# A change to a kernel

A Trainium2 kernel in raw Bass. Each change is traced through the code before it is run; then its result is given, and at the end why.

## The inputs

From the reference program:

~~~python
D_MODEL = 1024
BATCH = 1
SEQ = 512
DEPTH = 2
N_GROUPS = 4
GROUP_WIDTH = D_MODEL // N_GROUPS
D_MIX = N_GROUPS * GROUP_WIDTH
HEAD_DIM = 64
CHUNK = 64
EPS = 1e-6
MASK_VALUE = -1e30
MIN_POS = 1e-30
HA = GROUP_WIDTH // HEAD_DIM
DK_A = HEAD_DIM
DV_A = HEAD_DIM
HB = GROUP_WIDTH // HEAD_DIM
DK_B = HEAD_DIM // 2
DV_B = HEAD_DIM
GLA_GATE_RANK = 16
GLA_GATE_NORMALIZER = 16.0
HC = GROUP_WIDTH // HEAD_DIM
MLA_Q_RANK = 256
MLA_KV_RANK = 128
MLA_NOPE = 64
MLA_ROPE = 32
MLA_V = HEAD_DIM
ROPE_THETA = 10000.0
Q_BLOCK = 128
HD = GROUP_WIDTH // HEAD_DIM
DK_D = HEAD_DIM
DV_D = HEAD_DIM
GDN_CONV = 4
D_FF = 2816
FFN_CONV = 3
IN_SPLITS = (
    HA * DK_A, HA * DK_A, HA * DV_A, HA * DV_A,
    HB * DK_B, HB * DK_B, HB * DV_B, GLA_GATE_RANK, HB * DV_B,
    MLA_Q_RANK, MLA_KV_RANK, MLA_ROPE,
    HD * DK_D, HD * DK_D, HD * DV_D, HD, HD, HD * DV_D,
)
D_IN = sum(IN_SPLITS)
N_A_LAYERS = DEPTH // 2
N_B_LAYERS = DEPTH - N_A_LAYERS
MAIN_W = (3 * D_MODEL) // 4
def setup_inputs(seed=0):
    out = dict(first_inputs(seed))
    for name, value in second_inputs(seed + 1).items():
        if name != "x":
            out[name + "_2"] = value
    return out
def setup_inputs(seed=0):
    import zlib
    import numpy as np
    out = dict(_drawn_inputs(seed))
    spreads = {}
    factors = {'mla_q_norm_g': 2.733,
     'mem_2': 2.969,
     'a_norm_2': 8.0,
     'a_q_norm_2': 8.0,
     'a_k_norm_2': 8.0,
     'a_lambda_q1_2': 8.0,
     'a_lambda_k1_2': 6.183,
     'a_lambda_k2_2': 5.481,
     'a_subln_2': 8.0,
     'kv_norm_2': 8.0,
     'b_norm_2': 8.0,
     'mem_norm_2': 8.0,
     'mem_w_kv_2': 2.918,
     'mem_q_norm_2': 8.0,
     'mem_k_norm_2': 8.0}
    for name, (base, spread) in spreads.items():
        noise = np.random.default_rng([zlib.crc32(name.encode()), seed]).standard_normal(out[name].shape)
        drawn = base * np.exp(spread * noise) if base else spread * noise
        out[name] = jnp.asarray(drawn.astype(out[name].dtype))
    for name, factor in factors.items():
        out[name] = (out[name] * factor).astype(out[name].dtype)
    return out
~~~

## The kernel

This version passes the check below. Parts that the changes do not touch are left out, as marked.

~~~python
import numpy as np
import concourse.bass as bass
from concourse import mybir
from contextlib import ExitStack
F32 = mybir.dt.float32
F32R = mybir.dt.float32r
ACT = mybir.ActivationFunctionType
ALU = mybir.AluOpType
AX = mybir.AxisListType
P = 128
S = 512
D = 1024
KD = D // P
TT = S // P
# ... lines 15 to 27 left out
class Plan:
    def __init__(self):
        self.blocks = []
        self.units = []
        self.first = {}
    def unit(self, name, source, nk, pieces, rows=P, width=1):
        start = len(self.blocks)
        for k in range(nk):
            for w in range(width):
                mine = [(max(o - w * P, 0), c + max(w * P - o, 0), min(o + n, (w + 1) * P) - max(o, w * P))
                        for o, c, n in pieces if o < (w + 1) * P and o + n > w * P]
                self.blocks.append((source, k * P, rows, mine))
        self.first[name] = len(self.units)
        self.units.append((name, start, nk * width))
        return start
    def again(self, name):
        _, start, n = self.units[-1]
        self.first[name] = len(self.units)
        self.units.append((name, start, n))
# ... lines 47 to 50 left out
        return max(i for i, (_, s, n) in enumerate(self.units)
                   if s < (slot + 1) * SLOT_BLOCKS and s + n > slot * SLOT_BLOCKS)
def cols(c, n=P):
    return [(0, c, n)]
# ... lines 55 to 61 left out
def layer_plan():
# ... lines 63 to 92 left out
    for j in range(NFF):
        p.unit(f"gate{j}", "ffn_w_gate", KD, cols(P * j))
        p.unit(f"up{j}", "ffn_w_up", KD, cols(P * j))
    for i in range(KD):
        p.unit(f"down{i}", "ffn_w_down", NFF, cols(P * i))
    return p
MAIN = 768
GATE = 8
def late_plan(kind):
    p = Plan()
    qk = (("q", "w_in", 0), ("k", "w_in", MAIN)) if kind == "diff" else (("k", "w_kv", 0), ("q", "w_in", 0))
# ... lines 104 to 112 stand in the diff
        if kind == "stick" and n == "k":
            values()
    for i in range(2):
        p.unit(f"qm{i}", "w_in", KD, cols(qm + P * i))
    for i in range(2):
        p.unit(f"mk{i}", "mem_w_kv", KD, cols(P * i))
    p.unit("mv", "mem_w_kv", KD, [(0, 256, 256)], width=2)
    for i in range(GATE):
        p.unit(f"g{i}", "w_in", KD, cols(qm + 256 + P * i))
    if kind == "diff":
        values()
    for i in range(KD):
        p.unit(f"out{i}", "w_out", KD, cols(P * i))
# ... lines 126 to 128 left out
    for b, block in enumerate(plan.blocks):
# ... lines 130 to 235 left out
    for n, src in (("pre_mix", "pre_mix_g"), ("post_mix", "post_mix_g"), ("pre_ffn", "pre_ffn_g"),
                   ("post_ffn", "post_ffn_g"), ("mq_g", "mla_q_norm_g"), ("mkv_g", "mla_kv_norm_g"),
                   ("gk_b", "gla_b_gk")):
        put(n, by_tile(a[src][l]))
    for n, src in (("hgrn_g", "hgrn_norm_g"), ("gla_g", "gla_norm_g"), ("gdn_g", "gdn_norm_g")):
# ... lines 241 to 246 left out
class Order:
    def __init__(self, eng, sem):
        self.eng, self.sem, self.count = eng, sem, {}
    def __call__(self, ins, sem=None):
        sem = sem or self.sem
        ins.then_inc(sem, 1)
        self.count[sem.num] = self.count.get(sem.num, 0) + 1
        self.eng.wait_ge(sem, self.count[sem.num])
    def tell(self, sem):
        self.eng.sem_inc(sem, 1)
        self.count[sem.num] = self.count.get(sem.num, 0) + 1
class Chain:
# ... lines 259 to 264 left out
    def __call__(self, ins, sem=None):
        sem = sem or self.order.sem
        ins.then_inc(sem, 1)
        count = self.order.count
        count[sem.num] = count.get(sem.num, 0) + 1
# ... lines 270 to 274 left out
class Banks:
    def __init__(self, banks, ready, used):
        self.banks, self.ready, self.used = banks, ready, used
        self.filled = self.taken = 0
    def fill(self, pe):
        n, self.filled = self.filled, self.filled + 1
        if n >= len(self.banks):
            pe.wait_ge(self.used, n - len(self.banks) + 1)
        return self.banks[n % len(self.banks)]
# ... lines 284 to 286 left out
    def take(self, eng):
        n, self.taken = self.taken, self.taken + 1
        eng.wait_ge(self.ready, n + 1)
        return self.banks[n % len(self.banks)]
class Chip:
# ... lines 292 to 298 left out
    def __init__(self, nc, ctx):
# ... lines 300 to 315 left out
        self.arena = sb("arena", ARENA * S)
        self.stat = sb("stat", 64)
        self.banks = ctx.enter_context(nc.psum_tensor("banks", [P, 8 * 512], F32))
# ... lines 319 to 326 left out
    def h(self, k):
        return self.hT[:, k * S:(k + 1) * S]
    def o(self, k):
        return self.oT[:, k * S:(k + 1) * S]
    def t(self, i, n=1):
        return self.arena[:, i * S:(i + n) * S]
# ... lines 333 to 338 left out
    def c(self, name):
        o, w = CONST[name]
        return self.const[:, o:o + w]
    def s(self, name, i=0, n=1):
        o, _ = SMALL[name] if name in SMALL else SMALL2[name]
        return self.small[:, o + i:o + i + n]
    def start(self):
        self.dense = Banks(self.psum[0:2], self.sem("dense_ready"), self.sem("dense_used"))
        self.T = Banks(self.psum[2:4], self.sem("t_ready"), self.sem("t_used"))
# ... lines 348 to 351 left out
    def sem(self, name):
        return self.flags[name]
# ... lines 354 to 360 left out
class Stream:
    def __init__(self, chip, plan, slot_of):
        self.chip, self.plan, self.slot_of = chip, plan, slot_of
        self.free_after = {i + RING: plan.last_unit_of(i) for i in range(plan.slots - RING)}
    def block(self, b, n=1):
        at = (b // SLOT_BLOCKS % RING * SLOT_BLOCKS + b % SLOT_BLOCKS) * P
        return self.chip.ring[:, at:at + n * P]
# ... lines 368 to 375 left out
    def next_loads(self, sp, split):
        for b in range(RING):
# ... lines 378 to 380 left out
            sp.dma_start(self.chip.ring[:, at:at + SLOT_BLOCKS * P], self.slot_of(self.plan.slots + b)).then_inc(
# ... lines 382 to 385 left out
    def loads(self, sp, u0, u1, split=None):
# ... lines 387 to 391 left out
                        sp.wait_ge(self.chip.sem("dense_ready"), split.before)
                else:
                    sp.wait_ge(self.chip.sem("dense_ready"), self.free_after[i] - u0 + 1)
# ... lines 395 to 399 left out
    def units(self, *names):
        return self.plan.first[names[0]], self.plan.first[names[-1]] + 1
SPLIT_BLOCKS = 4
class Split:
    def __init__(self, chip, stream, u0, u1, tiles, before=0):
        self.chip, self.stream, self.tiles, self.before = chip, stream, tiles, before
        units = stream.plan.units
# ... lines 407 to 429 left out
    def scalar(self, act, u):
        for c in self.until(self.hi_made, u):
            b, n = self.chunks[c]
            self.stream.arrived(act, b)
            if c >= len(self.tiles):
                _, sem, count = self.used[c - len(self.tiles)]
                act.wait_ge(self.chip.sem(sem), count)
            hi = self.tiles[c % len(self.tiles)][0][:, 0:n * P]
            act.activation(hi, self.stream.block(b, n), ACT.Copy).then_inc(self.chip.sem("hi_ready"), 1)
            self.hi_made = c + 1
    def vector(self, vec, u):
        for c in self.until(self.lo_made, u):
            b, n = self.chunks[c]
            hi, lo = self.tiles[c % len(self.tiles)]
            vec.wait_ge(self.chip.sem("hi_ready"), c + 1)
            vec.tensor_tensor(lo[:, 0:n * P], self.stream.block(b, n), hi[:, 0:n * P].bitcast(F32),
                              ALU.subtract).then_inc(self.chip.sem("lo_ready"), 1)
            self.lo_made = c + 1
    def block(self, pe, b, n=1):
        c, i = self.chunk_of[b]
        if i == 0:
            pe.wait_ge(self.chip.sem("lo_ready"), c + 1)
        return [t[:, i * P:(i + n) * P] for t in self.tiles[c % len(self.tiles)]]
    def done(self, ins, b):
        c, i = self.chunk_of[b]
        if i == self.chunks[c][1] - 1 and self.used[c][1] == "part_used":
            ins.then_inc(self.chip.sem("part_used"), 1)
# ... lines 457 to 462 left out
    vec.tensor_tensor(lo, src, hi.bitcast(F32), ALU.subtract).then_inc(chip.sem("x_lo"), 1)
def split_product(chip, pe, split, u, rhs, each=None):
    _, b0, nk = split.stream.plan.units[u]
    bank = chip.dense.fill(pe)
    for k in range(nk):
        if each:
            each(k)
        w_hi, w_lo = split.block(pe, b0 + k)
        hi, lo = rhs(k)
        out = bank[:, 0:hi.shape[1]]
        pe.matmul(out, w_hi, hi, start=k == 0, stop=False)
        pe.matmul(out, w_hi, lo, start=False, stop=False)
        ins = pe.matmul(out, w_lo, hi, start=False, stop=k == nk - 1)
        if k < nk - 1:
            split.done(ins, b0 + k)
    ins.then_inc(chip.sem("dense_ready"), 1)
def product_steps(chip, pe, stream, u, rhs, m=P, each=None):
    _, b0, nk = stream.plan.units[u]
    bank = chip.dense.fill(pe)
# ... lines 482 to 487 left out
        ins = pe.matmul(bank[0:m, 0:r.shape[1]], stream.block(b0 + k)[0:r.shape[0], 0:m], r, start=k == 0, stop=k == nk - 1)
        if k == nk - 1:
            ins.then_inc(chip.sem("dense_ready"), 1)
        yield k
def product(*args, **more):
    for _ in product_steps(*args, **more):
        pass
def dense_evac(chip, act, ops):
    bank = chip.dense.take(act)
    for i, (func, scale, dst, rows) in enumerate(ops):
        ins = act.activation(dst, bank[rows, :], func, scale=scale)
        if i == len(ops) - 1:
            ins.then_inc(chip.sem("dense_used"), 1)
class Meanwhile:
    def __init__(self, chip, stream, u0, u1, evac, rhs):
        self.chip, self.stream, self.u0, self.u1, self.evac, self.rhs = chip, stream, u0, u1, evac, rhs
# ... lines 504 to 521 left out
    def scalar(self, act, n=99):
        for u in range(self.emptied, min(self.emptied + n, self.u1)):
            dense_evac(self.chip, act, self.evac[u - self.u0])
            self.emptied = u + 1
ALL = slice(0, P)
# ... lines 527 to 532 left out
def norm_sum(chip, pe, i, sq, width=S):
    if i and i % KD == 0:
        pe.wait_ge(chip.sem("rstd_ready"), i // KD)
# ... lines 536 to 538 left out
def norm_rstd(chip, act, order, n, r, count=KD, size=D, width=S):
    act.wait_ge(chip.sem("sums_ready"), (n + 1) * count)
    order(act.activation(r, chip.psum[NORM_BANK][:, 0:width], ACT.Ln, bias=chip.c("eps"), scale=1.0 / size))
    order(act.activation(r, r, ACT.Exp, scale=-0.5), chip.sem("rstd_ready"))
def rstd(chip, act, order, dst, bank, size, done, bias="eps"):
    order(act.activation(dst, bank, ACT.Ln, bias=chip.c(bias)[0:dst.shape[0]], scale=1.0 / size), chip.sem("t_used"))
    order(act.activation(dst, dst, ACT.Exp, scale=-0.5), done)
X_RSTD = 43
MISC, DR, DC, DZ, DZS = 0, 1, 7, 13, 15
# ... lines 548 to 551 left out
def input_stage(chip, stream, small_dram):
    nc = chip.nc
    chip.start()
    u0, u1 = stream.units("misc", "dz1")
# ... lines 556 to 559 left out
    hi, lo = chip.o_r, lambda k: chip.t_r(DZS + 2 + k)
    split = Split(chip, stream, u0 + 1, u1, pairs_of(chip.t_r, DZS + 2 + KD, 4), before=1)
    with nc.Block() as block:
# ... lines 563 to 589 left out
        def _(pe):
            product(chip, pe, stream, u0, chip.h, m=96, each=lambda k: pe.wait_ge(chip.sem("h_ready"), k + 1))
            for u in range(u0 + 1, u1):
                split_product(chip, pe, split, u, lambda k: (hi(k), lo(k)),
                              each=(lambda k: pe.wait_ge(chip.sem("x_lo"), k + 1)) if u == u0 + 1 else None)
# ... lines 595 to 602 left out
def delta_stage(chip, stream):
    nc = chip.nc
    chip.start()
    u0, u1 = stream.units("aq0", "ag1")
# ... lines 607 to 643 left out
    with nc.Block() as block:
# ... lines 645 to 656 left out
            ins.then_inc(chip.sem("t_ready"), 1)
# ... lines 658 to 667 left out
                ins.then_inc(chip.sem("t_ready"), 1)
# ... lines 669 to 674 left out
                ins.then_inc(chip.sem("t_ready"), 1)
# ... lines 676 to 680 left out
                ins.then_inc(chip.sem("t_ready"), 1)
# ... lines 682 to 711 left out
                    ins.then_inc(chip.sem("t_ready"), 1)
# ... lines 713 to 750 left out
                    ins.then_inc(chip.sem("t_ready"), 1)
# ... lines 752 to 786 left out
        def _(act):
# ... lines 788 to 790 left out
                act.activation(raw[i], cv[i], ACT.Sigmoid).then_inc(chip.sem("sig_ready"), 1)
# ... lines 792 to 795 left out
                rstd(chip, act, a, rn[i], chip.T.take(act), 1.0, chip.sem("rstd_ready"))
            bank = chip.T.take(act)
            a(act.activation(TINY[:, 0:32], bank[:, 0:32], ACT.Copy), chip.sem("t_used"))
# ... lines 799 to 807 left out
            a(act.activation(CUMS, bank[:, 0:32], ACT.Copy), chip.sem("t_used"))
# ... lines 809 to 814 left out
                a(act.activation(dst, bank.rearrange("p (t h d) -> p t h d", t=TT, h=2), ACT.Copy), chip.sem("t_used"))
            a.tell(chip.sem("tok_ready"))
            for ht in range(2):
                a(act.activation(EB[ht], chip.T.take(act), ACT.Exp), chip.sem("t_used"))
            a.tell(chip.sem("eb_ready"))
            for ht in range(2):
                a(act.activation(kbT[ht], chip.T.take(act), ACT.Copy), chip.sem("t_used"))
            a.tell(chip.sem("kbt_ready"))
            def empty(dst, done):
                a(act.activation(dst, chip.T.take(act).rearrange("p (o d) -> p o d", o=4), ACT.Copy), chip.sem("t_used"))
                a.tell(chip.sem(done))
# ... lines 826 to 842 left out
                    a(act.activation(UW[2 * p + i], chip.T.take(act), ACT.Copy), chip.sem("t_used"))
# ... lines 844 to 851 left out
                rstd(chip, act, a, rn[ht], chip.T.take(act), 64.0, chip.sem("rstd_ready"))
        @block.vector
        def _(vec):
# ... lines 855 to 864 left out
                vec.wait_ge(chip.sem("sig_ready"), i + 1)
# ... lines 866 to 871 left out
                vec.wait_ge(chip.sem("rstd_ready"), i + 1)
# ... lines 873 to 888 left out
            flat = lambda ap: ap.rearrange("p t h d -> p (t h) d")
# ... lines 890 to 924 left out
                    v(tt(w.XT, w.NT, bcast(chip.c("ident"), 4), ALU.add), chip.sem("x16_ready"))
# ... lines 926 to 955 left out
                vec.wait_ge(chip.sem("rstd_ready"), 5 + ht)
# ... lines 957 to 959 left out
def gla_stage(chip, stream, group, names, evac, work):
    nc = chip.nc
    chip.start()
    u0, u1 = stream.units(*names)
# ... lines 964 to 991 left out
    VT, LFT = 0, nj
    E_EARLY, KDT, E_LATE, UPD = nj + 1, nj + 5, nj + 6, nj + 10
# ... lines 994 to 1001 left out
    with nc.Block() as block:
# ... lines 1003 to 1006 left out
        def _(pe):
# ... lines 1008 to 1013 left out
                ins.then_inc(chip.sem("t_ready"), 1)
# ... lines 1015 to 1029 left out
            def decays(half):
                for quad in range(2):
                    banks = [chip.T.fill(pe), chip.T.fill(pe)]
# ... lines 1033 to 1041 left out
                                    ins.then_inc(chip.sem("t_ready"), 1)
# ... lines 1043 to 1049 left out
            ins.then_inc(chip.sem("t_ready"), 1)
            meanwhile.tensor(pe, blocks=2)
            pe.wait_ge(chip.sem("t_used"), LFT + 1)
# ... lines 1053 to 1058 left out
            ins.then_inc(chip.sem("t_ready"), 1)
# ... lines 1060 to 1063 left out
            pe.wait_ge(chip.sem("t_used"), KDT + 1)
            banks = [chip.T.fill(pe), chip.T.fill(pe)]
# ... lines 1066 to 1073 left out
                            ins.then_inc(chip.sem("t_ready"), 1)
                        if h == nh - 1 and c == NCH - 2:
                            ins.then_inc(chip.sem("t_ready"), 1)
# ... lines 1077 to 1128 left out
                act.activation(V_TOK[:, :, 2 * j:2 * j + 2, :], bank, ACT.Copy).then_inc(chip.sem("t_used"), 1)
# ... lines 1130 to 1137 left out
                                       scale=1.0 if hgrn else 1.0 / 16.0).then_inc(chip.sem("t_used"), 1)
# ... lines 1139 to 1151 left out
        def _(vec):
            v = Order(vec, chip.sem("vec_step"))
            tt, stt, ts = vec.tensor_tensor, vec.scalar_tensor_tensor, vec.tensor_scalar
            free, cut = Chain(v), Chain(v)
# ... lines 1156 to 1205 left out
            banks = [chip.T.full(vec, UPD), chip.T.full(vec, UPD + 1)]
# ... lines 1207 to 1283 left out
    def scalar(self, act, a, meanwhile=None):
        chip, n = self.chip, len(self.units)
        front, back = Chain(a), Chain(a)
        for i in range(n + self.lag + 2):
            if meanwhile and i % 2 == 0:
                meanwhile.scalar(act, 1)
            alternate(self.exponentials(act, front, i) if i < n else iter(()), self.rest_scalar(act, back, i))
        front.turn()
        back.turn()
# ... lines 1293 to 1314 left out
    def vector(self, vec, v, meanwhile=None):
        n = len(self.units)
        front, back = Chain(v), Chain(v)
        for i in range(n + self.lag):
            if meanwhile and i % 2 == 0:
                meanwhile.vector(vec, 1)
            alternate(self.maxima(vec, front, i) if i < n else iter(()), self.weights(vec, back, i - self.lag) if i >= self.lag else iter(()))
        front.turn()
        back.turn()
# ... lines 1324 to 1363 left out
def latent_stage(chip, stream):
# ... lines 1365 to 1387 left out
    with nc.Block() as block:
# ... lines 1389 to 1392 left out
        def _(pe):
            for i in range(3):
# ... lines 1395 to 1398 left out
                if i > 0:
                    ins.then_inc(chip.sem("t_ready"), 1)
            for h in range(4):
                product(chip, pe, stream, uq + h, lambda k: cq[k], m=96, each=lambda k: pe.wait_ge(chip.sem("q_ready"), k + 1))
# ... lines 1403 to 1405 left out
            b0 = stream.plan.units[uq + 8][1]
            stream.arrived(pe, b0)
            for half in range(2):
# ... lines 1409 to 1412 left out
                ins.then_inc(chip.sem("dense_ready"), 1)
            for i, x in enumerate(QH + KH[0:1]):
                pe.wait_ge(chip.sem("rope_ready"), i + 1)
                pe.matmul(chip.V.fill(pe)[0:96, :], chip.c("ropem")[0:96, 0:96], x[0:96, :], start=True, stop=True).then_inc(chip.sem("v_ready"), 1)
# ... lines 1417 to 1420 left out
        def _(act):
# ... lines 1422 to 1427 left out
            for h in range(4):
                a(act.activation(QH[h][0:96, :], chip.dense.take(act)[0:96, :], ACT.Copy), chip.sem("dense_used"))
                a.tell(chip.sem("rope_ready"))
            for h in range(4):
                a(act.activation(KH[h][0:64, :], chip.dense.take(act)[0:64, :], ACT.Copy), chip.sem("dense_used"))
# ... lines 1433 to 1435 left out
            for half in range(2):
                bank = chip.dense.take(act).rearrange("p (t h d) -> p t h d", t=2, h=4)
                a(act.activation(V_TOK[:, 2 * half:2 * half + 2, :, :], bank, ACT.Copy), chip.sem("dense_used"))
# ... lines 1439 to 1441 left out
        def _(pool):
            p = Order(pool, chip.sem("pool_step"))
            for k, part in enumerate(PART):
                pool.wait_ge(chip.sem("dense_used"), 10 + k + 1)
                p(pool.tensor_tensor(chip.h(k), chip.h(k), part, ALU.add))
        @block.vector
        def _(vec):
# ... lines 1449 to 1462 left out
            vec.wait_ge(chip.sem("dense_used"), 10)
# ... lines 1464 to 1476 left out
def out_stage(chip, stream):
# ... lines 1478 to 1481 left out
    with nc.Block() as block:
# ... lines 1483 to 1494 left out
        def _(act):
            a = Order(act, chip.sem("act_step"))
            act.preload_act_table_set(EXP_LN)
            for k in range(KD):
                act.wait_ge(chip.sem("dense_used"), k + 1)
# ... lines 1500 to 1506 left out
        def _(vec):
            v = Order(vec, chip.sem("vec_step"))
            for k in range(KD):
                v(vec.tensor_tensor(chip.h(k), chip.h(k), chip.dense.take(vec), ALU.add), chip.sem("dense_used"))
# ... lines 1511 to 1513 left out
def glu_stage(chip, stream):
# ... lines 1515 to 1523 left out
    with nc.Block() as block:
# ... lines 1525 to 1529 left out
        def _(pe):
            for u in range(u0, down):
                split_product(chip, pe, split, u, lambda k: (chip.o_r(k), chip.h_r(k)),
                              each=(lambda k: pe.wait_ge(chip.sem("x_lo"), k + 1)) if u == u0 else None)
            for u in range(down, u1):
                split_product(chip, pe, split, u, lambda k: (chip.t_r(HI + k), chip.t_r(LO + k)),
                              each=(lambda k: pe.wait_ge(chip.sem("x_lo"), KD + k + 1)) if u == down else None)
# ... lines 1537 to 1541 left out
        def _(act):
# ... lines 1543 to 1548 left out
            for j in range(NFF + 2):
                if j < NFF:
# ... lines 1551 to 1554 left out
                    a(act.activation(gate[j % 2], chip.dense.take(act), ACT.Copy), chip.sem("dense_used"))
                    a.tell(chip.sem("gate_ready"))
                    split.scalar(act, u0 + 2 * j + 1)
                    a(act.activation(up[j % 2], chip.dense.take(act), ACT.Copy), chip.sem("dense_used"))
# ... lines 1559 to 1566 left out
            for k in range(KD):
# ... lines 1568 to 1570 left out
                act.activation(chip.h(k), bank, ACT.Copy).then_inc(chip.sem("dense_used"), 1)
# ... lines 1572 to 1577 left out
        def _(vec):
# ... lines 1579 to 1588 left out
            for j in range(NFF + 2):
                if j < NFF:
# ... lines 1591 to 1593 left out
                    vec.wait_ge(chip.sem("gate_ready"), j + 1)
# ... lines 1595 to 1607 left out
            vec.wait_ge(chip.sem("dense_used"), 2 * NFF + KD)
            residual(chip, vec, v, chip.h, lambda k: chip.s("post_ffn", k), r, None, chip.sem("res_ready"))
    chip.finish(chip.w_loaded)
LQ, LK, LV, LQM, LG8, LSIG, LKM, LVM, LMEM, LCOS, LSIN, LSPLIT = 0, 6, 12, 18, 20, 28, 30, 31, 32, 36, 37, 46
# ... lines 1612 to 1620 left out
def parts_of_h(chip, kind, which):
    if kind == "diff":
        return lambda k: (chip.o_r(k), chip.h_r(k))
# ... lines 1624 to 1632 stand in the diff
    diff = kind == "diff"
    u0, u1 = stream.units("q0" if diff else "k0", "mv")
    mem = lambda k: chip.t(LMEM, 4)[:, MEM * k:MEM * (k + 1)]
    KM = chip.t(LKM).rearrange("p (i m) -> p i m", i=2)
    VM = chip.t(LVM).rearrange("p (i c) -> p i c", i=2)
    VT = chip.t(LV, 6).rearrange("p (t c) -> p t c", t=TT)
    h_kv, h_b = parts_of_h(chip, kind, "kv"), parts_of_h(chip, kind, "b")
    cut = u1 - 3
    if diff:
        tiles = pairs_of(chip.t_r, LSPLIT, 4)
# ... lines 1643 to 1650 stand in the diff
    r, rm = chip.t(X_RSTD), chip.t(work + 2)[:, 0:MEM]
    POS, ANG, TURN, COSA = (chip.t(i) for i in (work + 3, work + 4, work + 6, work + 7))
    PROD = chip.t(LG8)[:, 0:128]
    operands = [(dst(k), parts(k)) for (_, dst), parts in zip(gains, (h_kv, h_b)) for k in range(KD)]
    name = lambda u: stream.plan.units[u][0]
    with nc.Block() as block:
        @block.sync
        def _(sp):
            sp.dma_start(chip.t(LMEM, 4), mem_dram).then_inc(chip.sem("mem_ready"), 16)
            if diff:
                sp.dma_start(chip.small[:, 0:SMALL2_COLS], small_dram).then_inc(chip.sem("small_in"), 16)
                sp.dma_start(POS.bitcast(mybir.dt.int32), pos_dram).then_inc(chip.sem("x_in"), 16)
# ... lines 1663 to 1675 stand in the diff
            for u in range(cut, u1):
                n = name(u)
                if n[:2] == "mk":
                    product(chip, pe, stream, u, mem, each=lambda k: pe.wait_ge(chip.sem("q_ready"), k + 1))
                else:
                    b0 = stream.plan.units[u][1]
                    bank = chip.dense.fill(pe)
                    for i in range(2):
                        for k in range(KD):
                            if (b0 + 2 * k) % SLOT_BLOCKS == 0 or k == 0:
                                stream.arrived(pe, b0 + 2 * k)
                            ins = pe.matmul(bank[:, 256 * i:256 * i + 256], mem(k)[:, i * P:(i + 1) * P], stream.block(b0 + 2 * k, 2),
                                            start=k == 0, stop=k == KD - 1)
                    ins.then_inc(chip.sem("dense_ready"), 1)
        @block.scalar
        def _(act):
            a = Order(act, chip.sem("act_step"))
            act.preload_act_table_set(EXP_LN)
            def round_operand(i):
                x, (hi, _) = operands[i]
                act.wait_ge(chip.sem("h_ready"), i + 1)
                hi_part(chip, act, i, x, hi)
            for i in range(KD):
                round_operand(i)
                if i == 0:
                    split.scalar(act, u0 - 1)
            later = list(range(KD, len(operands)))
# ... lines 1703 to 1710 stand in the diff
                    act.activation(KM[:, int(n[2]), :], bank[:, 0:MEM], ACT.Copy).then_inc(chip.sem("dense_used"), 1)
                elif n == "mv":
# ... lines 1713 to 1724 stand in the diff
                        if k >= 4:
                            act.wait_ge(chip.sem("sums_ready"), k - 3)
                        act.activation(sq[k % 4], mem(k), ACT.Square).then_inc(chip.sem("sq_ready"), 1)
                if j == MEM_AT + KD // 2 + 1:
                    norm_rstd(chip, act, a, 0, rm, width=MEM)
            if diff:
                act.wait_ge(chip.sem("tab_ready"), 1)
                a(act.activation(chip.t(LSIN), ANG, ACT.Sin))
                a(act.activation(chip.t(LCOS), COSA, ACT.Sin))
# ... lines 1734 to 1736 left out
        def _(vec):
# ... lines 1738 to 1777 left out
            def rest(i):
                x, (hi, lo) = operands[i]
                lo_part(chip, vec, i, x, hi, lo)
            for i in range(KD):
                normalise(i)
                if i == 1:
                    split.vector(vec, u0 - 1)
                if i >= 1:
# ... lines 1786 to 1795 stand in the diff
                next(walk, None)
                if j == MEM_AT + KD // 2 + 1:
                    vec.wait_ge(chip.sem("rstd_ready"), 1)
# ... lines 1799 to 1802 left out
            if diff:
                vec.wait_ge(chip.sem("soft_ready"), 1)
                v(tt(chip.stat[:, 42:43], chip.stat[:, 40:41], chip.stat[:, 41:42], ALU.subtract))
# ... lines 1806 to 1831 stand in the diff
    def on(self, **does):
        self.does, self.next = does, 0
        return self
    def walk(self, name, n):
        for job in self.jobs[self.next:self.next + n]:
            self.does[name](job)
# ... lines 1838 to 1840 left out
    def scalar(self, act, n):
        self.walk("scalar", n)
    def vector(self, vec, n):
        self.walk("vector", n)
    def rest(self):
        left, self.next = self.jobs[self.next:], 0
        return left
def late_prepare_stage(chip, stream, kind, layer, work):
# ... lines 1849 to 1855 stand in the diff
        items += [(chip.t(LQ + i), chip.s("q_g")) for i in range(6)] + [(chip.t(LK + i), chip.s("k_g")) for i in range(6)]
    sq, r = [chip.t(work), chip.t(work + 1)], [chip.t(work + 2), chip.t(work + 3)]
    TMP = chip.t(work + 4)
    sig = [chip.t(LSIG), chip.t(LSIG + 1)]
    n = len(items)
    name = lambda u: stream.plan.units[u][0]
    h = parts_of_h(chip, kind, "b")
    if diff:
        tiles = pairs_of(chip.t_r, LSPLIT, 4)
# ... lines 1865 to 1871 stand in the diff
    with nc.Block() as block:
        @block.sync
        def _(sp):
# ... lines 1875 to 1885 stand in the diff
                    pe.wait_ge(chip.sem("sq_ready"), i + 1)
# ... lines 1887 to 1892 stand in the diff
                    pe.matmul(chip.V.fill(pe), chip.c("ropep"), x, start=True, stop=True).then_inc(chip.sem("v_ready"), 1)
            if attn:
                pe.wait_ge(chip.sem("kn_ready"), n)
                attn.tensor(pe, later.on(tensor=make))
            for job in later.rest():
                make(job)
# ... lines 1899 to 1917 stand in the diff
            for i in range(n):
                if i >= 2:
                    act.wait_ge(chip.sem("kn_ready"), i - 1)
                rstd(chip, act, a, r[i % 2], chip.T.take(act), 64.0, chip.sem("rstd_ready"))
                if i + 1 < n:
# ... lines 1923 to 1928 stand in the diff
                attn.scalar(act, a, later.on(scalar=empty))
            for job in later.rest():
                empty(job)
        @block.vector
# ... lines 1933 to 1942 stand in the diff
            split.vector(vec, u0 - 1)
            for i in range(n + 1):
                if i < n:
# ... lines 1946 to 1948 left out
                    if i < len(jobs):
                        follow(jobs[i])
                if i >= 4:
                    x, _ = items[i - 1]
                    bank = chip.V.take(vec)
                    v(tt(TMP, bank, chip.t(LSIN), ALU.mult), chip.sem("v_used"))
# ... lines 1955 to 1975 left out
def diff_stage(chip, work):
    nc = chip.nc
    chip.start()
    VT = chip.t(LV, 6).rearrange("p (t c) -> p t c", t=TT)
# ... lines 1980 to 2005 left out
def stick_stage(chip, work):
    nc = chip.nc
    chip.start()
    VT = chip.t(LV, 6).rearrange("p (t c) -> p t c", t=TT)
# ... lines 2010 to 2017 left out
    with nc.Block() as block:
        @block.tensor
        def _(pe):
            banks = {}
# ... lines 2022 to 2070 left out
        def _(act):
            act.preload_act_table_set(EXP_LN)
            act.activation(IDENT, chip.c("ident"), ACT.Copy).then_inc(chip.sem("hi_ready"), 1)
            act.activation(MASK, chip.c("sbmask"), ACT.Copy).then_inc(chip.sem("hi_ready"), 1)
            for s in range(n + 2):
# ... lines 2076 to 2081 left out
                if 1 <= s <= n:
# ... lines 2083 to 2091 left out
                    act.activation(A[u % 2][:, :, 0:wide], Z.banks[u % 3][:, :, 0:wide], ACT.Exp).then_inc(chip.sem("a_ready"), 1)
# ... lines 2093 to 2096 left out
        def _(vec):
# ... lines 2098 to 2106 left out
            def softplus(s):
# ... lines 2108 to 2111 left out
                tt(L[s % 3][:, :, 0:wide], Z.banks[s % 3][:, :, 0:wide], TMP[s % 2][:, :, 0:wide], ALU.max).then_inc(chip.sem("l_ready"), 1)
# ... lines 2113 to 2129 left out
def late_out_stage(chip, stream, kind, work, out):
    nc = chip.nc
    chip.start()
    diff = kind == "diff"
# ... lines 2134 to 2138 left out
    hi, lo = (lambda k: chip.t_r(k)), (lambda k: chip.t_r(KD + k))
    split = Split(chip, stream, u0, u1, pairs_of(chip.t_r, LSPLIT, 4))
    with nc.Block() as block:
# ... lines 2142 to 2152 left out
        def _(pe):
            for h in range(nn):
                pe.wait_ge(chip.sem("sq_ready"), h + 1)
                pe.matmul(chip.T.fill(pe), chip.c("ones"), sq[h], start=True, stop=True).then_inc(chip.sem("t_ready"), 1)
            for u in range(u0, u1):
                split_product(chip, pe, split, u, lambda k: (hi(k), lo(k)),
                              each=(lambda k: pe.wait_ge(chip.sem("x_lo"), k + 1)) if u == u0 else None)
                if diff and u >= u0 + 2:
                    pe.wait_ge(chip.sem("gate_ready"), u - u0 - 1)
                    pe.matmul(chip.psum[NORM_BANK], chip.c("ones"), xsq[(u - u0) % 2], start=u == u0 + 2, stop=False).then_inc(
                        chip.sem("sums_ready"), 1)
            if diff:
                for k in range(KD - 2, KD):
                    pe.wait_ge(chip.sem("gate_ready"), k + 1)
# ... lines 2167 to 2169 left out
        def _(act):
# ... lines 2171 to 2183 left out
            def square(k):
# ... lines 2185 to 2187 left out
                act.activation(xsq[k % 2], chip.x(k), ACT.Square).then_inc(chip.sem("gate_ready"), 1)
            for k in range(KD):
                split.scalar(act, u0 + k)
                bank = chip.dense.take(act)
                a(act.activation(chip.h(k), bank, ACT.Copy), chip.sem("dense_used"))
# ... lines 2193 to 2200 left out
        def _(vec):
            v = Order(vec, chip.sem("vec_step"))
            tt, stt = vec.tensor_tensor, vec.scalar_tensor_tensor
            for h in range(KD + 1):
                if h < KD:
                    x = chip.h(h) if diff or h < 6 else chip.t(LMEM + h - 6)
                    if h < nn:
                        vec.wait_ge(chip.sem("rstd_ready"), h + 1)
                        v(stt(x, x, chip.s("subln"), r[h % 2], ALU.mult, ALU.mult), chip.sem("kn_ready"))
                        v(stt(chip.o(h), x, 1.0 - LAMBDA_INIT, chip.t(LG8 + h), ALU.mult, ALU.mult), chip.sem("prod_ready"))
                    else:
                        v(tt(chip.o(h), x, chip.t(LG8 + h), ALU.mult), chip.sem("prod_ready"))
# ... lines 2213 to 2223 left out
def late_layer(chip, kind, layer, small_dram, pos_dram, mem_dram, w_dram, first_slot, out=None):
    plan = late_plan(kind)
# ... lines 2226 to 2235 left out
def setup_stage(chip, stream, const_dram, x_dram, lb_dram):
# ... lines 2237 to 2241 left out
    with nc.Block() as block:
        @block.sync
        def _(sp):
            half = KD // 2 * S
# ... lines 2246 to 2298 left out
def hybrid_network(nc, a_const, a_x, a_lb, a_small1, a_w, a_small2, a_pos, a_mem, out):
    plan = layer_plan()
# ... lines 2301 to 2325 left out
def arrays_for(a):
    plan = layer_plan()
# ... lines 2328 to 2330 left out
    for kind, l in (("diff", 0), ("stick", 1)):
        src = {"mem_w_kv": a["mem_w_kv_2"][l], "w_kv": a["w_kv_shared_2"]}
# ... lines 2333 to 2354 left out
~~~

## The check

Each version is built for the chip and then run in the instruction-level simulator with its race detector on. The run must end, and the outputs must be finite and agree with the reference within bounds. A version can fail by a data race, a semaphore race, a deadlock, NaN or inf, wrong values, a read of memory that it has not written, or a refusal by the build. The simulator fills memory that was never written with NaN and refuses most reads of bytes that still belong to an earlier tile.

## Change 1, to the kernel above

~~~diff
--- before.py
+++ after.py
@@ -104,9 +104,8 @@
     v = ("w_in", 2 * MAIN) if kind == "diff" else ("w_kv", MAIN)
     qm = 3 * MAIN if kind == "diff" else MAIN
     def values():
-        for i in range(3):
-            p.unit(f"v{i}", v[0], KD, [(0, v[1] + 256 * i, 256)], width=2)
-            p.again(f"v{i}b")
+        for i in range(6):
+            p.unit(f"v{i}", v[0], KD, cols(v[1] + P * i))
     for n, source, c in qk:
         for i in range(6):
             p.unit(f"{n}{i}", source, KD, cols(c + P * i))
@@ -1624,9 +1623,6 @@
     if which == "kv":
         return lambda k: (chip.t_r(LG8 + k), chip.h_r(k))
     return lambda k: (chip.t_r(LSPLIT + k), chip.o_r(k))
-def jobs_of(stream, u0, u1):
-    name = lambda u: stream.plan.units[u][0]
-    return [[u, u + 1] if name(u)[0] == "v" else [u] for u in range(u0, u1) if name(u)[-1] != "b"]
 def late_project_stage(chip, stream, kind, layer, small_dram, pos_dram, mem_dram, work):
     nc = chip.nc
     chip.start()
@@ -1643,8 +1639,8 @@
     else:
         tiles = [(chip.t_r(i), chip.t_r(i + 1)) for i in (LSPLIT + 8, LSIG, work + 3, work + 6)]
     split = Split(chip, stream, u0, cut, tiles)
-    jobs = jobs_of(stream, u0, cut)
-    job_of = {job[-1]: j for j, job in enumerate(jobs)}
+    jobs = list(range(u0, cut))
+    flat = value_tiles(chip, kind)
     MEM_AT = 2
     gains = [("a_norm", chip.h)] if diff else [("kv_norm", chip.h), ("b_norm", chip.o)]
     sq = [chip.t(work + i // 2)[:, MEM * (i % 2):MEM * (i % 2 + 1)] for i in range(4)]
@@ -1663,13 +1659,12 @@
             stream.loads(sp, u0, u1, split)
         @block.tensor
         def _(pe):
-            for j, job in enumerate(jobs):
-                n = name(job[0])
-                if n[0] == "v":
-                    token_major(chip, pe, split, job[0], h_kv)
-                else:
-                    src, base = (h_kv, 0) if diff or n[0] == "k" else (h_b, KD)
-                    split_product(chip, pe, split, job[0], src, each=lambda k: pe.wait_ge(chip.sem("x_lo"), base + k + 1))
+            for j, u in enumerate(jobs):
+                n = name(u)
+                src, base = (h_kv, 0) if diff or n[0] in "kv" else (h_b, KD)
+                split_product(chip, pe, split, u, src, each=lambda k: pe.wait_ge(chip.sem("x_lo"), base + k + 1))
+                if j and name(u - 1)[0] == "v":
+                    turn_values(chip, pe, flat, int(name(u - 1)[1]), u - u0)
                 if MEM_AT < j <= MEM_AT + KD // 2:
                     for k in range(2 * (j - MEM_AT - 1), 2 * (j - MEM_AT)):
                         norm_sum(chip, pe, k, sq, MEM)
@@ -1703,8 +1698,8 @@
             for u in range(u0, u1):
                 n = name(u)
                 if u < cut:
-                    split.scalar(act, u + 1 if n[0] == "v" else u)
-                    if later and n[-1] != "b":
+                    split.scalar(act, u)
+                    if later:
                         round_operand(later.pop(0))
                 if n[:2] == "mk":
                     bank = chip.dense.take(act)
@@ -1713,12 +1708,14 @@
                     bank = chip.dense.take(act).rearrange("p (i c) -> p i c", i=2)
                     act.activation(VM, bank, ACT.Copy).then_inc(chip.sem("dense_used"), 1)
                 elif n[0] == "v":
-                    empty_values(chip, act, VT, n)
+                    dense_evac(chip, act, [(ACT.Copy, 1.0, flat[int(n[1]) % 2], ALL)])
                 else:
                     base = LQM if n[:2] == "qm" else LQ if n[0] == "q" else LK
                     scale = HEAD ** -0.5 if not diff and n[0] == "q" and n[:2] != "qm" else 1.0
                     dense_evac(chip, act, [(ACT.Copy, scale, chip.t(base + int(n[-1])), ALL)])
-                j = job_of.get(u, -1)
+                if u0 < u < cut and name(u - 1)[0] == "v":
+                    empty_values(chip, act, VT, int(name(u - 1)[1]))
+                j = u - u0 if u < cut else -1
                 if MEM_AT <= j < MEM_AT + KD // 2:
                     act.wait_ge(chip.sem("mem_ready"), 16)
                     for k in range(2 * (j - MEM_AT), 2 * (j - MEM_AT) + 2):
@@ -1786,10 +1783,10 @@
                     rest(i - 1)
             rest(KD - 1)
             later = list(range(KD, len(operands)))
-            for j, job in enumerate(jobs):
+            for j, u in enumerate(jobs):
                 if later:
                     normalise(later[0])
-                split.vector(vec, job[-1])
+                split.vector(vec, u)
                 if later:
                     rest(later.pop(0))
                 next(walk, None)
@@ -1806,26 +1803,17 @@
                 v(ts(chip.stat[:, 42:43], chip.stat[:, 42:43], LAMBDA_INIT, None, ALU.add))
     chip.finish()
 LAMBDA_INIT = 0.8 - 0.6 * float(np.exp(-0.3 * 0))
-def token_major(chip, pe, split, u, h):
-    b0, _ = split.stream.plan.units[u][1:]
-    banks = [chip.dense.fill(pe), chip.dense.fill(pe)]
-    for k in range(KD):
-        w_hi, w_lo = split.block(pe, b0 + 2 * k, 2)
-        hi, lo = h(k)
-        for t in range(TT):
-            out = banks[t // 2][:, 256 * (t % 2):256 * (t % 2) + 256]
-            mine = slice(t * P, (t + 1) * P)
-            pe.matmul(out, hi[:, mine], w_hi, start=k == 0 and t % 2 == 0, stop=False)
-            pe.matmul(out, hi[:, mine], w_lo, start=False, stop=False)
-            ins = pe.matmul(out, lo[:, mine], w_hi, start=False, stop=k == KD - 1 and t % 2 == 1)
-            if k == KD - 1 and t % 2:
-                ins.then_inc(chip.sem("dense_ready"), 1)
-        if k < KD - 1:
-            split.done(ins, b0 + 2 * k + 1)
-def empty_values(chip, act, VT, name):
-    i, half = int(name[1]), name[-1] == "b"
-    bank = chip.dense.take(act).rearrange("p (t c) -> p t c", t=2)
-    act.activation(VT[:, 2 * half:2 * half + 2, 256 * i:256 * i + 256], bank, ACT.Copy).then_inc(chip.sem("dense_used"), 1)
+def value_tiles(chip, kind):
+    return [chip.t(i) for i in ((LMEM, LMEM + 1) if kind == "diff" else (LCOS, LSIN))]
+def turn_values(chip, pe, tiles, i, evacuated):
+    bank = chip.T.fill(pe)
+    pe.wait_ge(chip.sem("dense_used"), evacuated)
+    for t in range(TT):
+        ins = pe.transpose(bank[:, t * P:(t + 1) * P], tiles[i % 2][:, t * P:(t + 1) * P], chip.c("ident"))
+    ins.then_inc(chip.sem("t_ready"), 1)
+def empty_values(chip, act, VT, i):
+    bank = chip.T.take(act).rearrange("p (t c) -> p t c", t=TT)
+    act.activation(VT[:, :, i * P:(i + 1) * P], bank, ACT.Copy).then_inc(chip.sem("t_used"), 1)
 class Later:
     def __init__(self, jobs):
         self.jobs, self.next = jobs, 0
@@ -1849,7 +1837,7 @@
     nc = chip.nc
     chip.start()
     diff = kind == "diff"
-    u0, u1 = stream.units("g0", "v2b" if diff else f"g{GATE - 1}")
+    u0, u1 = stream.units("g0", "v5" if diff else f"g{GATE - 1}")
     VT = chip.t(LV, 6).rearrange("p (t c) -> p t c", t=TT)
     items = [(chip.t(LKM), chip.s("mem_k", layer))] + [(chip.t(LQM + i), chip.s("mem_q", layer)) for i in range(2)]
     if diff:
@@ -1865,7 +1853,8 @@
     else:
         tiles = pairs_of(chip.h_r, 0, 4)
     split = Split(chip, stream, u0, u1, tiles)
-    jobs = jobs_of(stream, u0, u1)
+    jobs = list(range(u0, u1))
+    flat = value_tiles(chip, kind)
     SIG_AFTER = GATE // 2
     attn = None if diff else Attention(chip, memory_units(chip, lambda i: chip.t(LMEM + i)), chip.psum[4:6], work + 2, chip.stat)
     later = Later(jobs[n + 1:])
@@ -1875,11 +1864,8 @@
             stream.loads(sp, u0, u1, split)
         @block.tensor
         def _(pe):
-            def make(job):
-                if name(job[0])[0] == "v":
-                    token_major(chip, pe, split, job[0], h)
-                else:
-                    split_product(chip, pe, split, job[0], h)
+            def make(u):
+                split_product(chip, pe, split, u, h)
             for i in range(n + 1):
                 if i < n:
                     bank = chip.T.fill(pe)
@@ -1887,6 +1873,8 @@
                     pe.matmul(bank, chip.c("blk64"), sq[i % 2], start=True, stop=True).then_inc(chip.sem("t_ready"), 1)
                 if i < len(jobs):
                     make(jobs[i])
+                if 0 < i <= len(jobs) and name(jobs[i - 1])[0] == "v":
+                    turn_values(chip, pe, flat, int(name(jobs[i - 1])[1]), i)
                 if i >= 4:
                     x, _ = items[i - 1]
                     pe.wait_ge(chip.sem("kn_ready"), i)
@@ -1899,19 +1887,22 @@
         @block.scalar
         def _(act):
             a = Order(act, chip.sem("act_step"))
-            def empty(job):
-                split.scalar(act, job[-1])
-                for u in job:
-                    if name(u)[0] == "v":
-                        empty_values(chip, act, VT, name(u))
-                        continue
-                    dense_evac(chip, act, [(ACT.Copy, 1.0, chip.t(LG8 + u - u0), ALL)])
-                    if (u - u0) % SIG_AFTER == SIG_AFTER - 1:
-                        act.wait_ge(chip.sem("dense_used"), u - u0 + 1)
-                        for j in range(u - u0 - SIG_AFTER + 1, u - u0 + 1):
-                            if j >= 2:
-                                act.wait_ge(chip.sem("gate_ready"), j - 1)
-                            a(act.activation(sig[j % 2], chip.t(LG8 + j), ACT.Sigmoid), chip.sem("sig_ready"))
+            def empty(u):
+                split.scalar(act, u)
+                n = name(u)
+                if n[0] == "v":
+                    dense_evac(chip, act, [(ACT.Copy, 1.0, flat[int(n[1]) % 2], ALL)])
+                    return
+                dense_evac(chip, act, [(ACT.Copy, 1.0, chip.t(LG8 + u - u0), ALL)])
+                if (u - u0) % SIG_AFTER == SIG_AFTER - 1:
+                    act.wait_ge(chip.sem("dense_used"), u - u0 + 1)
+                    for j in range(u - u0 - SIG_AFTER + 1, u - u0 + 1):
+                        if j >= 2:
+                            act.wait_ge(chip.sem("gate_ready"), j - 1)
+                        a(act.activation(sig[j % 2], chip.t(LG8 + j), ACT.Sigmoid), chip.sem("sig_ready"))
+            def turned(i):
+                if 0 < i <= len(jobs) and name(jobs[i - 1])[0] == "v":
+                    empty_values(chip, act, VT, int(name(jobs[i - 1])[1]))
             act.preload_act_table_set(EXP_LN)
             split.scalar(act, u0 - 1)
             a(act.activation(sq[0], items[0][0], ACT.Square), chip.sem("sq_ready"))
@@ -1923,6 +1914,7 @@
                     a(act.activation(sq[(i + 1) % 2], items[i + 1][0], ACT.Square), chip.sem("sq_ready"))
                 if i < len(jobs):
                     empty(jobs[i])
+                turned(i)
             for job in jobs[n:n + 1]:
                 empty(job)
             if attn:
@@ -1933,10 +1925,10 @@
         def _(vec):
             v = Order(vec, chip.sem("vec_step"))
             tt, stt = vec.tensor_tensor, vec.scalar_tensor_tensor
-            def follow(job):
-                split.vector(vec, job[-1])
-                g = job[0] - u0
-                if name(job[0])[0] == "g" and g % SIG_AFTER == SIG_AFTER - 1:
+            def follow(u):
+                split.vector(vec, u)
+                g = u - u0
+                if name(u)[0] == "g" and g % SIG_AFTER == SIG_AFTER - 1:
                     for j in range(g - SIG_AFTER + 1, g + 1):
                         vec.wait_ge(chip.sem("sig_ready"), j + 1)
                         v(tt(chip.t(LG8 + j), chip.t(LG8 + j), sig[j % 2], ALU.mult), chip.sem("gate_ready"))
~~~

### Trace

**Step 1. The hunks, in order.**
- `late_plan.values`: three 256-wide units, each with an `again` twin, become six 128-wide units `v0..v5`.
- `jobs_of` is removed. `jobs` becomes a plain unit range in both stages.
- Project stage: `flat = value_tiles(...)`. PE runs `split_product` for v, then `turn_values` one unit later. ScalarE evacuates v to `flat`, then runs `empty_values` one unit later. VectorE takes `split.vector(vec, u)`.
- `token_major` is replaced by `turn_values`, which uses T banks, `dense_used` and `t_ready`. `empty_values` now takes from `chip.T` and increments `t_used`.
- Prepare stage: end unit `v5`, `make(u)`, `turn_values` at `i`, `empty(u)`, `turned(i)`, `follow(u)`.

**Step 2. Plan and stream counts.** The old values took 3 * 8 * 2 = 48 blocks, and the new ones take 6 * 8 = 48. Old v units gave two `dense_ready` increments for two entries. New ones give one for one entry, through `ins.then_inc(chip.sem("dense_ready"), 1)`. `self.free_after[i] - u0 + 1` therefore still counts units. The body of `Split.__init__` is left out, but v units now have the shape of the q and k units it already handles.

**Step 3. Layout of the new values.** `split_product` leaves [128 features, 512 tokens] in one 2 KiB bank. Four transposes of 128 columns give [token, feature] blocks at `t * P`. `empty_values` views the bank as (t=4, c=128) and writes `VT[:, :, i*P:(i+1)*P]`; six of these fill 768 columns per t. Input, identity and output are fp32, with SBUF sources and a PSUM output. Nothing accumulates in that bank, so each transpose clearing `has_written` bits loses no data. The shapes and indices agree.

**Step 4. Project stage, kind stick.** Jobs are k0..5, v0..5, q0..5, qm0..1, twenty in all. At j=7 (v1), PE runs `split_product(v1)`, then `turn_values` of v0 with `dense_used >= 7`. Units 0..6 evacuated give exactly 7, and v0 is index 6. ScalarE at u=7 evacuates v1 to `flat[1]`, then takes T fill 0. Could the evacuation of v2 overwrite `flat[0]` while PE reads it? The take waits `t_ready >= 1` before ScalarE reaches v2, which orders it. Last trip: j=12 (q0) turns v5 with `dense_used >= 12`. Both engines do six turns. T fill 2 waits `t_used >= 1`, given by the v0 copy.

**Step 5. Tiles 36 and 37 in stick.** The printed writers of LCOS and LSIN are under `if diff`. The stick split tiles are 54/55, 28/29, work+3/4 and work+6/7. The value of `work` is left out, as are VectorE's lines 1738 to 1777. Among the printed lines nothing else uses 36 or 37 here, and project calls no `Order` on `t_used`.

**Step 6. Memory norm in project.** Squares run at j=2..5, sums at j=3..6, and rstd at j=7. Unit 7's lo parts come from `split.vector` calls that VectorE makes before `vec.wait_ge(chip.sem("rstd_ready"), 1)`, so PE has them for ScalarE's evacuation. No cycle appears.

**Step 7. Prepare stage, kind diff: pairing of T.** n = 3 + 12 = 15, and jobs are g0..7, v0..5 (14). PE at i fills T for item i, makes job i, and for i=9..14 turns v(i-9). The T order is items 0..9, v0, item 10, v1, ..., item 14, v5. ScalarE takes item i in `rstd`, empties job i, then runs `turned(i)`, which is the same order. At i=14, `evacuated`=14 equals all fourteen evacuations. PE's fill for item 10 is fill number 11 and needs `t_used >= 10`, met by item 9's Ln. No deadlock follows. Tiles 32 and 33 held mem, last read by the previous stage's `mv`, and the diff version has no `attn` here.

**Step 8. Who counts `t_used` in this stage?** `rstd` does `order(act.activation(dst, bank, ACT.Ln, ...), chip.sem("t_used"))` and then an Exp of `dst` in place. `Order.__call__` raises its private `self.count[sem.num]` and waits for that value. The new `empty_values` does a plain `.then_inc(chip.sem("t_used"), 1)`, which the private count never sees. Before the change, T here was evacuated only through `rstd`; values used `dense_used`.
- i=0: count 1. The semaphore was 0 before Ln, so the wait needs this Ln.
- i=9: count 10. Before Ln the semaphore reaches 9, so the wait still binds. Then `turned(9)` makes it 10, uncounted.
- i=10: Ln of item 10 raises count to 11. The semaphore without this Ln is 10 items + v0 = 11. `wait_ge(t_used, 11)` can pass before this Ln finishes.
- i=14: count 15, against 14 + 5 = 19 increments before Ln. The wait is wholly slack.

**Step 9. Does another line order Ln before Exp?** At i=10, `order(act.activation(dst, dst, ACT.Exp, scale=-0.5), done)` follows directly. Ln writes `r[0]` [128, 512] and Exp reads and rewrites the same bytes. The only wait between them is the stale one. ScalarE's queue is strict FIFO, but that is issue order. The Trainium skill's VectorE page, on the DRAIN, reports a same-engine read-after-write with no semaphore reading stale, including a ScalarE accumulator output used as the next `scale`, and says the vendor's compiler wants a semaphore for such a pair. The `Order` wait was that semaphore, so Exp is left unordered with Ln.

**Step 10. Could this count as a semaphore race or deadlock instead?** Both sources of `t_used` are on ScalarE in a fixed sequence, and every private wait is too low, never too high. Nothing hangs. PE's `t_used` thresholds use `Banks.filled`, which counts the turns too. What breaks is memory order.

**Step 11. Remaining places.** `flat` reuse in prepare is guarded as in step 4: `turned(i)` waits `t_ready` before job i+1 overwrites that tile. `later` is `jobs[16:]`, empty for diff. For stick n=3 the jobs are g only, so `turned` never fires. `follow` keeps the gate order.

**Step 12. Weighing.** The one fault found is in the diff layer's prepare stage, from item 10 on. `empty_values` increments `t_used` outside `Order`, so `rstd`'s Ln to Exp wait is already satisfiable. That missing order exists on every schedule. The forecast is a data race on `r[0]` between Ln and Exp on ScalarE; unseen leniency toward one engine's own pairs is the main way it could pass.

Verdict before the run: it fails with a data race (chance of passing: 10 in 100).

### Result

The version failed with a data race.

~~~text
RaceCondition: Single-core race (core 0)
READ(arena) without proper synchronization with prior op WRITE(arena) which is Activation instruction #1219, but this READ is only synchronized with Activation instructions through #1218.
Prior Instruction I-10078 : ACT Activation wait:S[t_ready]>=12 out=[dt.float32@arena_set+20480:[[28672, 128], [1, 512]]] in=[dt.float32@banks_set+1536:[[4096, 128], [1, 512]], dt.float32@const_set+2502:[[3528, 128], [1, 1]], 0.015625, 0] func=ActivationFunctionType.Ln  update:S[t_used]++1
Current Instruction I-10080 : ACT Activation wait:S[t_used]>=11 out=[dt.float32@arena_set+20480:[[28672, 128], [1, 512]]] in=[dt.float32@arena_set+20480:[[28672, 128], [1, 512]], 0, -0.5, 0] func=ActivationFunctionType.Exp  update:S[rstd_ready]++1
~~~

## Trying a fix

Step 8 found this fault. The message shows it: I-10078 is item 10's Ln (`t_ready` >= 12), and I-10080 is its Exp, which waits only for `t_used` >= 11, a count already reached without Ln. The `t_used` increments of `empty_values` have to go through the same `Order`.

~~~diff
--- before.py
+++ after.py
@@ -1715,5 +1715,5 @@
                     dense_evac(chip, act, [(ACT.Copy, scale, chip.t(base + int(n[-1])), ALL)])
                 if u0 < u < cut and name(u - 1)[0] == "v":
-                    empty_values(chip, act, VT, int(name(u - 1)[1]))
+                    empty_values(chip, act, a, VT, int(name(u - 1)[1]))
                 j = u - u0 if u < cut else -1
                 if MEM_AT <= j < MEM_AT + KD // 2:
@@ -1812,7 +1812,7 @@
         ins = pe.transpose(bank[:, t * P:(t + 1) * P], tiles[i % 2][:, t * P:(t + 1) * P], chip.c("ident"))
     ins.then_inc(chip.sem("t_ready"), 1)
-def empty_values(chip, act, VT, i):
+def empty_values(chip, act, order, VT, i):
     bank = chip.T.take(act).rearrange("p (t c) -> p t c", t=TT)
-    act.activation(VT[:, :, i * P:(i + 1) * P], bank, ACT.Copy).then_inc(chip.sem("t_used"), 1)
+    order(act.activation(VT[:, :, i * P:(i + 1) * P], bank, ACT.Copy), chip.sem("t_used"))
 class Later:
     def __init__(self, jobs):
@@ -1903,5 +1903,5 @@
             def turned(i):
                 if 0 < i <= len(jobs) and name(jobs[i - 1])[0] == "v":
-                    empty_values(chip, act, VT, int(name(jobs[i - 1])[1]))
+                    empty_values(chip, act, a, VT, int(name(jobs[i - 1])[1]))
             act.preload_act_table_set(EXP_LN)
             split.scalar(act, u0 - 1)
~~~

After v0's copy the private count is 11, so item 10's Ln raises it to 12 and its Exp needs that Ln. Each copy adds a wait on its own completion only, so the total of `t_used` stays the same and no cycle arises. The project stage starts its own `Order` at zero and has no other printed `t_used` source. The remaining risk is a later fault in the stick layer, which the first race hid, perhaps on tiles 36 and 37. Chance of passing: 84 in 100.

The patched version passed the check.

The pass bears out the missing order between Ln and Exp as the cause. The patch both counts each value copy and waits for it, and no run tried the count alone; the patched version was not run on a chip. The patch cures the fault, since item 10's Exp now waits for its own Ln. It gives up the overlap of each value copy with ScalarE's next instruction, in the project stage too, where no printed `rstd` uses `t_used` and no run tested whether that hunk is needed. The printed lines show no other place to mend.

## Why change 1 failed

The deciding rule is in the code and the check's message: `Order` counts only its own increments, and Exp's read of the bytes that Ln wrote on the same engine needs a wait that cannot be met before Ln completes. In the passing kernel the same `rstd` was safe because values were counted on `dense_used`. Harm on a chip was not tested; the stale reads that the Trainium skill reports are of other instruction pairs.

The trace in hindsight. Step 8 decided it, and the counts its conclusion rests on hold: 11 increments before item 10's Ln against a count of 11, and 14 + 5 = 19 against 15 at i=14. Step 9, that no other wait stands between Ln and Exp, holds too.

One line of step 8 is false: it says that `turned(9)` makes the semaphore 10. Item 9's Ln has already made it 10, so `turned(9)` makes it 11, as the next line of the step needs. Step 10's "every private wait is too low" is also too wide: the waits of items 0 to 9 are exact, and the shortfall begins at item 10. Neither slip changes the verdict.

The result settles the one doubt left in step 12: the checker does report a pair on one engine. The patched version's pass supports steps 4, 7 and 11 in the simulator, on T order, tile reuse and deadlock. Step 2 leaned on the omitted body of `Split.__init__`, and step 5 left `work` and part of VectorE's block open; neither bears on the failure.

To carry over. When a change adds an increment to a semaphore that a helper tracks with its own running count, check that the new increment goes through that same counter. Otherwise recompute the helper's later waits on that semaphore and see whether any can be met without the instruction it is meant to wait for.
